# A change to a kernel

A Trainium2 kernel in raw Bass. Each change is traced through the code before it is run; then its result is given, and at the end why.

## The inputs

From the reference program:

~~~python
D_MODEL = 1024
BATCH = 1
SEQ = 512
DEPTH = 1
MEM_TOKENS = 256
N_MEM_HEADS = 4
DH_MEM = 128
MEM_WIDTH = N_MEM_HEADS * DH_MEM
N_DIFF_HEADS = 8
DH_DIFF = 64
DIFF_Q_WIDTH = N_DIFF_HEADS * 2 * DH_DIFF
DIFF_V_WIDTH = N_DIFF_HEADS * 2 * DH_DIFF
Q_BLOCK = 128
POOL_WINDOWS = (2, 4, 8, 16)
POOL_GROUPS = len(POOL_WINDOWS)
POOL_GROUP_WIDTH = 128
POOL_WIDTH = POOL_GROUPS * POOL_GROUP_WIDTH
N_BRANCHES = 3
IN_COLS = 2 * DIFF_Q_WIDTH + DIFF_V_WIDTH + POOL_WIDTH + MEM_WIDTH + N_BRANCHES * D_MODEL
D_FF = 2816
CONV_WIDTH = 3
NORM_EPS = 1e-6
DEPTH_2 = 2
GRID_W = 64
CTX_LEN = 256
HEAD_DIM = 64
ROPE_THETA = 10000.0
EPS = 1e-6
NEG_INF = -1e30
ATTN_SCALE = HEAD_DIM ** -0.5
A_HEADS = 8
A_KV_HEADS = 2
B_HEADS = 8
B_KV_HEADS = 2
B_WINDOW = 128
C_WIDTH = 512
C_CONV = 31
D_HEADS = 8
NA_KH = 8
NA_KW = 16
A_Q = A_HEADS * HEAD_DIM
A_KV = A_KV_HEADS * HEAD_DIM
B_Q = B_HEADS * HEAD_DIM
B_KV = B_KV_HEADS * HEAD_DIM
D_W = D_HEADS * HEAD_DIM
EVEN_IN = sum(EVEN_WIDTHS)
def setup_inputs(seed=0):
    out = dict(first_inputs(seed))
    for name, value in second_inputs(seed + 1).items():
        if name != "x":
            out[name + "_2"] = value
    return out
def setup_inputs(seed=0):
    import zlib
    import numpy as np
    out = dict(_drawn_inputs(seed))
    spreads = {}
    factors = {'lambda_k1': 3.181,
     'lambda_q2': 3.335,
     'norm_mem': 8.0,
     'conv_b': 3.311,
     'ctx_2': 5.928,
     'mod_b_2': 8.0,
     'norm_g_2': 8.0,
     'a_q_gain_2': 8.0,
     'a_k_gain_2': 8.0,
     'b_sink_2': 8.0,
     'c_dw_b_2': 42.828,
     'c_ln_g_2': 22.424,
     'c_ln_b_2': 57.481,
     'd_rpb_2': 8.0}
    for name, (base, spread) in spreads.items():
        noise = np.random.default_rng([zlib.crc32(name.encode()), seed]).standard_normal(out[name].shape)
        drawn = base * np.exp(spread * noise) if base else spread * noise
        out[name] = __import__('jax').numpy.asarray(drawn.astype(out[name].dtype))
    for name, factor in factors.items():
        out[name] = (out[name] * factor).astype(out[name].dtype)
    return out
~~~

## The kernel

This version passes the check below. Parts that the changes do not touch are left out, as marked.

~~~python
# ... lines 1 to 3 stand in the diff
import concourse.bass as bass
from concourse import mybir
from concourse.alu_op_type import AluOpType as ALU
F32 = mybir.dt.float32
F32R = mybir.dt.float32r
ACT = mybir.ActivationFunctionType
AX = mybir.AxisListType.X
P = 128
EPS = 1e-6
D_MODEL, SEQ, MEM, CTX = 1024, 512, 256, 256
DT = D_MODEL // P
NB = SEQ // P
CB = CTX // P
ALL = CTX + SEQ
# ... lines 18 to 23 left out
HEAD = 64
# ... lines 25 to 29 left out
MOD_COLS = 256
# ... lines 31 to 36 left out
    at, places = 0, {}
# ... lines 38 to 52 left out
def shape_tables():
# ... lines 54 to 76 left out
    q_col, k_col, _, used = near_columns()
# ... lines 78 to 91 left out
        self.at = {e: n + 1 for n, e in enumerate(self.events)}
# ... lines 93 to 96 left out
    def by(self, *event):
        event = event if len(event) > 1 else event[0]
        assert self.n < len(self.events) and self.events[self.n] == event, (self.name, event, self.events[self.n:self.n + 2])
        self.n += 1
        return self.sem, 1
ONE = lambda n: [1] * n
GATED_POOL = [1, 1, 2] * 4
JOBS = [("up_", ONE(4)), ("q", ONE(8)), ("k", ONE(8)), ("v", [0, 4] * 4), ("pg", GATED_POOL), ("qm", ONE(4)), ("km", ONE(4)),
# ... lines 105 to 109 left out
BY_ACT = dict(up_="-A-A", q="A" * 8, k="A" * 8, v="A" * 16, pg="AA--" * 4, qm="-A-A", km="-A-A", vm="-A-A", agt="AA--" * 4,
              mg="AA--" * 4, wo="A" * 8, dn="A" * 8, qA="AAAA", qB="AAAA", u0="--AA", u1="--AA", dq="AAAA", dk="AAAA",
              dv="A" * 12)
BY_DVE = dict(up_="D-D-", qm="D-D-", km="D-D-", vm="D-D-", qB="DDDD", wo2="D" * 8, u0="DD--", u1="DD--", cg="DDDD", wo3="D" * 8)
NORMS = ("h", "mem", "mix", "h2", "ffn", "hx0", "hx1", "c1", "final")
MOD_CHUNKS = 3 * D_MODEL // MOD_COLS
# ... lines 116 to 120 left out
def build(nc, a):
    PE, ACTE, DVE, POOL, SP = nc.tensor, nc.scalar, nc.vector, nc.gpsimd, nc.sync
# ... lines 123 to 125 left out
        at = base[0]
# ... lines 127 to 131 left out
    xT = sb("x_T", [P, DT, SEQ])
    hhi, hlo = sb("h_hi", [P, DT, SEQ], F32R), sb("h_lo", [P, DT, SEQ], F32R)
# ... lines 134 to 138 left out
    ones = sb("ones", [P, P])
# ... lines 140 to 145 left out
    modT = sb("mod_T", [P, 2, 24, 2])
# ... lines 147 to 160 left out
    def bank(b, n=512, off=0, parts=P):
        return ps[0:parts, b * 512 + off:b * 512 + off + n]
# ... lines 163 to 194 left out
    ahi, alo = put("a_hi", [P, DT, SEQ], F32R), put("a_lo", [P, DT, SEQ], F32R)
# ... lines 196 to 236 left out
    cT = nc.alloc_sbuf_tensor_at("ctx_T", [P, DT, CTX], F32, offset=R0)
# ... lines 238 to 307 left out
    for n, at in WORK_AT.items():
# ... lines 309 to 313 left out
    acc, asq = {}, {}
    for n, at in SUM_AT.items():
        put = region(at)
        acc[n] = put(f"sum_{n}", [P, SEQ])
        asq[n] = [put(f"sum_square_{n}{i}", [P, SEQ]) for i in range(2)]
# ... lines 319 to 327 left out
    first_chunk, n_chunks, chunk_last, round_after, n_tiles = {}, 0, [], {}, {}
    for job, ends in JOBS:
        first_chunk[job], u = n_chunks, 0
# ... lines 331 to 362 left out
    chunk_hi = signal("chunk_hi", range(n_chunks))
    chunk_lo = signal("chunk_lo", range(n_chunks))
    tile_done = signal("tile_done", [e for job, _ in JOBS for e in each(job, n_tiles[job])])
    freed_act = signal("freed_act", taken(BY_ACT))
    freed_dve = signal("freed_dve", taken(BY_DVE))
# ... lines 368 to 383 left out
    squared = signal("squared", [e for n in ("h2", "hx0", "layer", "c1", "final") for e in each(n, DT)])
    summed = signal("summed", [(n, t) for n in ("mix", "down", "layer", "c1", "final")
                               for t in range(n == "c1", DT - (n != "c1"))])
    last_square = signal("last_square", ("mix", "down"))
    h2_summed = signal("h2_summed", range(1, DT))
    cleared = signal("cleared", ["mix", "down", "layer", "final"])
    sqsum = signal("sqsum", [(n, t) for n in NORMS[2:] for t in (range(DT) if n == "hx0" else (DT - 1,))])
# ... lines 391 to 398 left out
    n_hi = signal("n_hi", [e for n in ("h", "mem") + applied for e in each(n, DT)])
    n_lo = signal("n_lo", [e for n in ("h", "mem") + applied for e in each(n, DT)])
    c_scaled = signal("c_scaled", range(DT))
# ... lines 402 to 407 left out
    qa_ctx_taken = signal("qa_ctx_taken", range(4))
    again_ctx_landed = nc.alloc_semaphore("ctx_again_landed")
    x_added = signal("x_added", each("mix", DT) + each("ffn", DT))
# ... lines 411 to 448 left out
    mod_set = signal("mod_set", mods)
# ... lines 450 to 542 left out
    def ring_bank(name, u):
        return BANK[name, u]
    def wait_bank(name, u):
        if BEFORE[name, u]:
            for s in EMPTIED[BEFORE[name, u]]:
                PE.wait_ge(*s)
# ... lines 549 to 562 left out
        return CTX if name in ("mem", "c0", "c1") else SEQ
# ... lines 564 to 567 left out
    FF = D_FF
    SOURCES = dict(
# ... lines 570 to 578 left out
        up=[c for i in range(FF // 256) for h in (0, FF) for c in at_cols(a["w_up"][0], h + 256 * i, h + 256 * i + 256)],
        dn=[c for t in range(8) for k in range(3)
            for c in at_cols(a["w_down"][0], P * t, P * t + P, P, 8 * k * P, min(8 * k + 8, FT) * P)],
        qA=at_cols(ev, 0, 512), qB=at_cols(ev, 1280, 1792), kA=at_cols(ev, 512, 640), vA=at_cols(ev, 640, 768), kB=at_cols(ev, 1792, 1920), vB=at_cols(ev, 1920, 2048),
        ag=at_cols(ev, 768, 1280), bg=at_cols(ev, 2048, 2560), wo2=at_cols(a["ev_w_out_2"][0], 0, 1024),
        u0=at_cols(od, 0, 256) + at_cols(od, 512, 768), u1=at_cols(od, 256, 512) + at_cols(od, 768, 1024),
        dq=at_cols(od, 1536, 2048), dk=at_cols(od, 2048, 2560), dv=at_cols(od, 2560, 3072), dg=at_cols(od, 3072, 3584),
        cg=at_cols(od, 1024, 1536), wo3=at_cols(a["od_w_out_2"][0], 0, 1024))
    CHUNKS = [c for job, _ in JOBS for c in SOURCES[job]]
# ... lines 588 to 644 left out
    def pool_squares():
        total = wdiag["h2"][:]
        for t in range(1, DT):
            POOL.wait_ge(*squared("h2", t))
            if t >= 2:
                POOL.wait_ge(*h2_summed(t - 1))
            POOL.tensor_tensor(total, total, wsq["h2"][t % 2][:], ALU.add).then_inc(*h2_summed.by(t))
# ... lines 652 to 654 left out
    def gpsimd_program():
        means = pool_windows()
        for c in range(n_chunks):
# ... lines 658 to 663 left out
            POOL.tensor_tensor(wlo[:, p, 0:n], raw[:, p, 0:n], f(whi[:, p, 0:n]), ALU.subtract).then_inc(*chunk_lo.by(c))
# ... lines 665 to 672 left out
            for at, heads_ in (("dq", (0, 1)), ("dk", (2, 3)), ("dg", (4, 5))):
                if c == first_chunk[at] + 2:
                    for head in heads_:
                        pool_bias(head)
            if 0 <= c - first_chunk["dg"] - 3 < 4:
                pool_gate_odd(c - first_chunk["dg"] - 3)
            if c == first_chunk["dg"] + 3:
                for head in (6, 7):
                    pool_bias(head)
    def chunk_views(c):
        _, kt, n = CHUNKS[c]
        return [t[:, c % PLACES, 0:kt * n].rearrange("p (k n) -> p k n", k=kt) for t in (whi, wlo)]
    def pair_views(c):
        assert c % 2 == 0
        return [t[:, c % PLACES:c % PLACES + 2, :].rearrange("p s (k n) -> p k s n", k=DT) for t in (whi, wlo)]
    def mm3(out, whi_, wlo_, xhi_, xlo_, first, last, flip=False):
        for n, (w, x) in enumerate(((wlo_, xhi_), (whi_, xlo_), (whi_, xhi_))):
# ... lines 690 to 695 stand in the diff
    def pe_tile(job, u, xs, hi, lo, kt, ready=None, order=None):
        b = ring_bank(job, u)
        wait_bank(job, u)
        for n, (xh, xl, tok_) in enumerate(xs):
            for i, k in enumerate(order or range(kt)):
                if ready:
                    ready(n, k)
                ins = mm3(bank(b + (1 if job == "vB" else 4) * n, tok_), hi[:, k], lo[:, k], xh[:, k, 0:tok_], xl[:, k, 0:tok_],
# ... lines 704 to 708 left out
        ins.then_inc(*tile_done.by(job, u))
        yield
    def pe_gemm(job, xs, ready=None, after_tile=None, first=0, order=None, tiles=None):
        for u in range(first, tiles or len(SOURCES[job])):
            c = first_chunk[job] + u
            PE.wait_ge(*chunk_lo(c))
            hi, lo = chunk_views(c)
            for _ in pe_tile(job, u, xs, hi, lo, DT, ready if u == 0 else None, order):
                yield
            if after_tile:
                after_tile(u)
    def pe_gated_branch(job, bx, kt, before_branch, ready):
        for j in range(4):
            c = first_chunk[job] + len(SOURCES[job]) // 4 * j
            for i in range(2):
                PE.wait_ge(*chunk_lo(c + i))
                hi, lo = chunk_views(c + i)
# ... lines 726 to 729 left out
            for i in range(2):
                n = c + 2 + (i if kt == DT else 0)
                PE.wait_ge(*chunk_lo(n))
                hi, lo = [w[:, :, (i * P if kt < DT else 0):(i * P if kt < DT else 0) + P] for w in chunk_views(n)]
                for _ in pe_tile(job, 4 * j + 2 + i, bx, hi, lo, kt, ready if j == i == 0 else None):
                    yield
    def pe_gemm_tokens(job, lhs, after_pair=None):
        for p in range(len(SOURCES[job]) // 2):
            c = first_chunk[job] + 2 * p
            PE.wait_ge(*chunk_lo(c + 1))
            hi, lo = pair_views(c)
# ... lines 741 to 751 left out
    def act_take(job, evict, long=lambda u: False):
# ... lines 753 to 759 left out
    def dve_take(job, evict, long=lambda u: False):
# ... lines 761 to 778 left out
    def act_copy(job, u, dst, src, scale=1.0):
        ACTE.wait_ge(*tile_done(job, u))
        ACTE.activation(dst, src, ACT.Copy, scale=scale).then_inc(*freed_act.by(job, u))
    def dve_copy(job, u, dst, src, scale=None):
# ... lines 783 to 787 left out
    def run(steps):
        for _ in steps:
            pass
    X = [(hhi, hlo, SEQ)]
# ... lines 792 to 798 left out
        dst, n, at, scale = T_COPIED[job]
# ... lines 800 to 804 left out
        dst, n, at, scale = T_COPIED[job]
# ... lines 806 to 809 left out
    def act_tokens(job, dst, every=False):
# ... lines 811 to 823 left out
    def pe_ctx_back(t):
        b, at = ctx_back_bank(t)
        for k in range(CB):
            ins = PE.transpose(bank(b, P, at + k * P), cin2[:, k, t * P:(t + 1) * P], ident[:])
        ins.then_inc(*fm_turned.by("c", t))
    def act_ctx_back(t):
        b, at = ctx_back_bank(t)
        ACTE.wait_ge(*fm_turned("c", t // 2 * 2 + 1))
        ACTE.activation(cT[:, t, :], bank(b, CTX, at), ACT.Copy).then_inc(*fm_act.by("c", t))
# ... lines 833 to 839 left out
    def act_token_to_split(name, hi, n, gain=None):
# ... lines 841 to 847 left out
    def dve_token_to_split(name, hi, lo, n, gain=None):
# ... lines 849 to 886 left out
    def pe_sum_of_sum(name, sum_, last):
        PE.wait_ge(*last)
        nb = tokens(name) // P
        for b in range(nb):
            ins = PE.matmul(bank(sum_bank(name), 1, b), sum_[:, b * P:(b + 1) * P], ones[:, 0:1], start=b == 0, stop=True,
                            skip_group_check=True)
        ins.then_inc(*sqsum.by(name, DT - 1))
    def pe_sum_and_last(name, of, waits):
        for n, (rows, wait) in enumerate(zip((acc[of], asq[of][(DT - 1) % 2]), waits)):
            PE.wait_ge(*wait)
            for b in range(NB):
                ins = PE.matmul(bank(7, 1, b), rows[:, b * P:(b + 1) * P], ones[:, 0:1], start=n == b == 0, stop=n == 1,
                                skip_group_check=True)
        ins.then_inc(*sqsum.by(name, DT - 1))
# ... lines 901 to 913 left out
    def pe_spread(name, b):
        PE.wait_ge(*rstd(name))
        nb = tokens(name) // P
        for k in range(nb):
            ins = PE.matmul(bank(b, P, k * P), statistics(name)[1][:, k:k + 1].to_broadcast([P, P]), ident[:])
        ins.then_inc(*spread.by(name))
# ... lines 920 to 925 left out
    def act_apply(name, hi, shift_of=None, beside=lambda t: None):
        n = tokens(name)
        to, of = orders(name)
        for t in range(DT):
            beside(t)
            ACTE.wait_ge(*n_scaled(name, t))
            if shift_of is None:
                ACTE.activation(hi[:, t, 0:n], wtmp[name][t % 3][:], ACT.Copy).then_inc(*n_hi.by(name, t))
            else:
                ACTE.activation(to(hi[:, t, 0:n]), of(wtmp[name][t % 3][:]), ACT.Identity,
                                bias=shift_of(t)).then_inc(*n_hi.by(name, t))
    def dve_apply(name, src, hi, lo, b, gain_of, shift_of=None):
        n = tokens(name)
        to, of = orders(name)
        def low(t):
            DVE.wait_ge(*n_hi(name, t))
            h = f(hi[:, t, 0:n])
            if shift_of is None:
                DVE.tensor_tensor(lo[:, t, 0:n], wtmp[name][t % 3][:], h, ALU.subtract).then_inc(*n_lo.by(name, t))
            else:
                DVE.scalar_tensor_tensor(to(lo[:, t, 0:n]), of(wtmp[name][t % 3][:]), shift_of(t), to(h), ALU.add,
                                         ALU.subtract).then_inc(*n_lo.by(name, t))
        DVE.wait_ge(*spread(name))
        for t in range(DT):
            if t >= 3:
                DVE.wait_ge(*n_lo(name, t - 3))
            DVE.scalar_tensor_tensor(wtmp[name][t % 3][:], src[:, t, :], gain_of(t), bank(b, n), ALU.mult,
                                     ALU.mult).then_inc(*n_scaled.by(name, t))
            if t:
                low(t - 1)
        low(DT - 1)
# ... lines 957 to 1030 left out
    def act_rms_of_rows(name, src, b, landed):
        rms_, _ = statistics(name)
# ... lines 1033 to 1120 left out
        for _ in range(4):
# ... lines 1122 to 1139 left out
        for _ in range(4):
# ... lines 1141 to 1150 left out
        for _ in range(4):
# ... lines 1152 to 1163 left out
    def pe_attention(x_, us, probs, probsT, before=lambda s: None):
        n = len(us)
        for s in range(n + 4):
# ... lines 1167 to 1177 left out
            if s < n:
# ... lines 1179 to 1182 left out
                for off, w, q_, k_ in u["scores"]:
                    ins = PE.matmul(ps[:, b * 512 + off:b * 512 + off + w], q_, k_, start=True, stop="added" not in u,
                                    skip_group_check="added" in u)
                for off, w, q_, k_ in u.get("added", ()):
                    ins = PE.matmul(ps[:, b * 512 + off:b * 512 + off + w], q_, k_, start=False, stop=True,
                                    skip_group_check=True)
# ... lines 1189 to 1205 left out
    def dve_attention(x_, us, probsT, scale=1.0, before=lambda s: None):
        n = len(us)
        for s in range(n + 4):
# ... lines 1209 to 1238 left out
            if 0 <= s - 2 < n:
                t, u = s - 2, us[s - 2]
                half = (u["n"] // P + 1) // 2 * P
                _, total, inv, esink = unit_stats(t)
# ... lines 1243 to 1254 left out
    def act_attention(x_, us, probs, probsT, scale=1.0, before=lambda s: None):
        n = len(us)
        for s in range(n + 4):
            if s < n:
                before(s)
            if 0 <= s - 1 < n:
                t, u, b = s - 1, us[s - 1], score_bank(x_, s - 1)
                neg_max, total, _, esink = unit_stats(t)
# ... lines 1263 to 1293 left out
        at, kinds = chained["dve"], mod_kinds(layer, m)
# ... lines 1295 to 1422 left out
    def act_gated_branch(job, after=lambda u: None, before_branch=lambda: None):
# ... lines 1424 to 1437 left out
    def dve_gated_branch(job, after=lambda u: None, before_branch=lambda: None):
# ... lines 1439 to 1538 left out
    def pe_branches():
        def before(s):
            if s == 0:
# ... lines 1542 to 1546 left out
                PE.wait_ge(*freed_dve("vm", 2))
        PE.wait_ge(*d_maxed(N_D - 1))
        PE.wait_ge(*d_copied(N_D - 1))
        at = pe_gated_branch("agt", [(ahi, alo, SEQ)], DT, lambda: pe_token_to_split(
            "ao", lambda t, k: qT[:, t, k * P:(k + 1) * P], DT, lambda t: head_scaled(t)),
            lambda n, k: PE.wait_ge(*ts_lo("ao", k)))
        for _ in range(5):
# ... lines 1554 to 1558 left out
    def act_branches():
# ... lines 1560 to 1562 left out
        at = act_gated_branch("agt", before_branch=lambda: act_token_to_split("ao", ahi, DT, subg))
        for _ in range(5):
            next(at)
        weave(at, act_attention("mem", mem_units, mprobs, mprobsT), 27, 20)
        def split(u):
            if u % 4 >= 2:
                t = u // 4 * 2 + u % 2
                if t == 0:
                    ACTE.wait_ge(*tile_done("agt", 15))
                ACTE.wait_ge(*mixed("mg", t))
                ACTE.activation(ahi[:, t, :], mixT[:, t, :], ACT.Copy, scale=0.5).then_inc(*mx_hi.by(t))
        run(act_gated_branch("mg", split, lambda: act_token_to_split("om", bhi, MEM_HEADS)))
    def dve_branches():
# ... lines 1576 to 1582 left out
        at = dve_gated_branch("agt", before_branch=lambda: dve_token_to_split("ao", ahi, alo, DT, subg))
        for _ in range(5):
            next(at)
        weave(at, dve_attention("mem", mem_units, mprobsT), 27, 20)
        def split(u):
            t = u // 4 * 2 + u % 2
            DVE.wait_ge(*mx_hi(t))
            DVE.scalar_tensor_tensor(alo[:, t, :], mixT[:, t, :], 0.5, f(ahi[:, t, :]), ALU.mult,
                                     ALU.subtract).then_inc(*mx_lo.by(t))
        run(dve_gated_branch("mg", split, lambda: dve_token_to_split("om", bhi, blo, MEM_HEADS)))
# ... lines 1593 to 1607 stand in the diff
            ins = PE.transpose(bank(ring_bank("x", t), P, k * P), xin2[:, k, t * P:(t + 1) * P], ident[:])
        ins.then_inc(*x_back.by(t))
    def act_mix():
        def evict(u):
            b = bank(ring_bank("wo", u))
            ACTE.wait_ge(*tile_done("wo", u))
            if u == DT - 1:
                ACTE.wait_ge(*summed("mix", u - 2))
                ACTE.activation(asq["mix"][u % 2][:], b, ACT.Square).then_inc(*last_square.by("mix"))
                ACTE.activation(yT[:, u, :], b, ACT.Copy).then_inc(*freed_act.by("wo", u))
                return
            ACTE.activation(yT[:, u, :], b, ACT.Copy)
            if u >= 2:
                ACTE.wait_ge(*summed("mix", u - 2))
            else:
                ACTE.wait_ge(*cleared("mix"))
            ACTE.activation(asq["mix"][u % 2][:], b, ACT.Square).then_inc(*freed_act.by("wo", u))
# ... lines 1625 to 1628 left out
        for t in range(DT):
            ACTE.wait_ge(*x_added("mix", t))
            ACTE.activation(hhi[:, t, :], xT[:, t, :], ACT.Identity, scale=col("norm_ffn_pre", t),
                            bias=zero1).then_inc(*n_hi.by("h2", t))
# ... lines 1633 to 1635 left out
            ACTE.activation(square[:], xT[:, t, :], ACT.Square).then_inc(*squared.by("h2", t))
# ... lines 1637 to 1640 left out
        ACTE.wait_ge(*spread("h2"))
        ACTE.activation(up_scale[:], bank(5), ACT.Copy).then_inc(*scale_set.by(0))
    def dve_mix():
        dve_clear("mix")
        for u in range(DT - 1):
            DVE.wait_ge(*freed_act("wo", u))
            dve_add_square("mix", u)
        dve_rstd("mix")
        DVE.wait_ge(*spread("mix"))
        for t in range(DT + 2):
            if t < DT:
                if t >= 2:
                    DVE.wait_ge(*x_added("mix", t - 2))
                dve_step(DVE.scalar_tensor_tensor(wtmp["mix"][t % 2][:], yT[:, t, :], col("norm_mix_post", t), bank(6),
                                                  ALU.mult, ALU.mult))
            if 1 <= t <= DT:
                DVE.wait_ge(dve_chain, chained["dve"] - (t < DT))
                DVE.wait_ge(*x_back(t - 1))
                DVE.tensor_tensor(xT[:, t - 1, :], bank(ring_bank("x", t - 1)), wtmp["mix"][(t - 1) % 2][:],
                                  ALU.add).then_inc(*x_added.by("mix", t - 1))
            if t >= 2:
                DVE.wait_ge(*n_hi("h2", t - 2))
                DVE.scalar_tensor_tensor(hlo[:, t - 2, :], xT[:, t - 2, :], col("norm_ffn_pre", t - 2),
                                         f(hhi[:, t - 2, :]), ALU.mult, ALU.subtract).then_inc(*n_lo.by("h2", t - 2))
        dve_rstd("h2")
        DVE.wait_ge(*scale_set(0))
    UP_FIRST = 3
    def pe_up_first():
        views = [chunk_views(first_chunk["up"] + u) for u in range(UP_FIRST)]
# ... lines 1670 to 1680 stand in the diff
    C_TURNS = {(20, 1): 0, (20, 3): 1, (20, 5): 2, (21, 1): 3, (21, 3): 4, (21, 5): 5, (22, 1): 6, (22, 3): 7}
    C_CHUNKS = {20: (0, 1, 2), 21: (3, 4, 5), 22: (6, 7)}
# ... lines 1683 to 1692 stand in the diff
            hi, lo = chunk_views(first_chunk["dn"] + c)
            if kk == 0:
                wait_bank("dn", u)
            for k in range(min(8, FT - 8 * kk)):
                kf = 8 * kk + k
                if u == 0:
                    PE.wait_ge(*ffn_lo(kf))
                ins = mm3(bank(ring_bank("dn", u)), hi[:, k, :], lo[:, k, :], fhi[:, kf, :], flo[:, kf, :], kf == 0,
                          kf == FT - 1)
                if (c, k) in C_TURNS:
                    pe_c_turn(C_TURNS[c, k])
# ... lines 1704 to 1717 stand in the diff
        else:
            PE.wait_ge(*c_scaled(t - 2))
        for k in range(CB):
            ins = PE.transpose(bank(6 + t % 2, P, k * P), cin[:, k, t * P:(t + 1) * P], ident[:])
        ins.then_inc(*c_turned.by(t))
    def pe_qa_ctx(u):
        c = first_chunk["qA"] + u
        PE.wait_ge(*chunk_lo(c))
        hi, lo = chunk_views(c)
        if u == 0:
            PE.wait_ge(*mod_set(1, MOD_LATE - 1))
        if u >= 2:
            PE.wait_ge(*qa_ctx_taken(u - 2))
        for k in range(DT):
            if u == 0:
                PE.wait_ge(*c_lo(k))
            ins = mm3(bank(4 + u % 2, CTX), hi[:, k, :], lo[:, k, :], chi[:, k, :], clo[:, k, :], k == 0, k == DT - 1)
            if k == DT - 1:
                ins.then_inc(*qa_ctx.by(u))
            yield
# ... lines 1738 to 1793 left out
    def act_c_rms():
        rms_, _ = statistics("c0")
# ... lines 1796 to 1825 left out
            DVE.wait_ge(*tile_done("up", n))
# ... lines 1827 to 1853 left out
        DVE.wait_ge(*tile_done("up", 43))
# ... lines 1855 to 1873 left out
    def shift(layer, cond_):
        return lambda t: modT[:, layer, t, cond_:cond_ + 1]
    def modulated_gain(layer, cond_):
        return lambda t: gsc[:, 2 * layer + cond_, t:t + 1]
# ... lines 1878 to 1882 left out
    def pe_rope(x_, n):
# ... lines 1884 to 1886 left out
        if x_ == "A":
            PE.wait_ge(*(freed_act("qA", n) if n < 4 else qk_ready("keys")))
            PE.wait_ge(*qk_ready("rotate"))
        turn = rotq if x_ == "A" and n < 4 else rotm
        PE.matmul(bank(ROPE_BANK[x_, n]), turn[:], ROPED[x_, n][:, CTX:]).then_inc(*rope_turned.by(x_, n))
    def dve_rope(x_, n):
# ... lines 1893 to 1905 left out
        DVE.tensor_tensor(s, s, w, ALU.add).then_inc(*roped.by(x_, n))
# ... lines 1907 to 1911 left out
    def act_keys_values(x_, u):
        job = "kv"[u] + x_
# ... lines 1914 to 1916 left out
        ACTE.wait_ge(*tile_done(job, 0))
        ACTE.activation(dst[:, CTX:], bank(b), ACT.Copy)
        ACTE.activation(dst[:, 0:CTX], bank(7 if job == "vB" else 4 + b, CTX), ACT.Copy).then_inc(*kv_taken.by(x_, u))
        act_round(first_chunk[job] + 3)
    def act_values(x_, b):
        ACTE.wait_ge(*v_turned(x_))
        for n in range(2):
            first, last = 4 * n, min(4 * n + 4, ALL // P)
# ... lines 1925 to 1955 stand in the diff
            if k == DT - 1:
                ins.then_inc(*tile_done.by("qA", u))
        for k in range(DT // 2):
# ... lines 1959 to 1964 stand in the diff
                pe_ctx_back(2 * u + 4)
                pe_ctx_back(2 * u + 5)
            for k in range(DT // 2, DT):
                PE.wait_ge(*n_lo("hx0", k))
# ... lines 1969 to 1982 left out
        def rope(n):
            PE.wait_ge(*(freed_act("qB", n) if n < 4 else kv_taken("B", 0)))
# ... lines 1985 to 1987 left out
        at = pe_gemm("vA", XC)
# ... lines 1989 to 1992 left out
        at = pe_gemm("kB", XC)
# ... lines 1994 to 1999 left out
        at = pe_gemm("qB", XC)
# ... lines 2001 to 2015 left out
        at = pe_gemm("vB", XC)
# ... lines 2017 to 2022 left out
        return pairs_
    def act_even_projections():
        def take_ctx(u):
            ACTE.wait_ge(*qa_ctx(u))
# ... lines 2027 to 2039 stand in the diff
                act_ctx_back(2 * u + 5)
            ACTE.wait_ge(*tile_done("qA", u))
            ACTE.activation(qT3["A"][:, u, CTX:], bank(ring_bank("qA", u)), ACT.Copy).then_inc(*freed_act.by("qA", u))
        run(act_take("qA", evict_a))
        ACTE.dma_start(band[:], a["t_band"]).then_inc(band_landed, 16)
        ACTE.wait_ge(*freed_act("qA", 3))
        for n in range(4):
            act_step(ACTE.activation(sq_tile[n][:], A_tiles[n], ACT.Square))
            act_after()
            ACTE.activation(A_tiles[n][:, 0:CTX], A_tiles[n][:, 0:CTX], ACT.Identity, scale=qgain,
# ... lines 2050 to 2053 left out
        ACTE.activation(qinv, bank(6, 48), ACT.Sqrt, bias=eps, scale=1.0).then_inc(*qk_rms.by("queries"))
# ... lines 2055 to 2062 left out
        at = act_take("qB", lambda u: act_copy("qB", u, qT3["B"][:, u, CTX:], bank(ring_bank("qB", u)), HEAD ** -0.5))
# ... lines 2064 to 2072 left out
    def dve_gains(layer):
        DVE.wait_ge(*mod_set(layer, (MOD_CHUNKS, MOD_LATE)[layer] - 1))
        for cn in range(2):
            g0 = places["norm_g_2"] + layer * DT
            ins = DVE.scalar_tensor_tensor(gsc[:, 2 * layer + cn, :], modT[:, layer, DT:2 * DT, cn], 1.0,
                                           cols[:, g0:g0 + DT], ALU.add, ALU.mult)
        ins.then_inc(*gains_set.by(layer))
    def dve_even_projections():
# ... lines 2081 to 2087 stand in the diff
        DVE.wait_ge(*qk_rms("queries"))
        dve_step(DVE.reciprocal(qinv, qinv))
        dve_after()
        DVE.tensor_scalar(qinv, qinv, -1.0, None, ALU.mult).then_inc(*qk_ready.by("queries"))
        DVE.wait_ge(*qk_rms("keys"))
# ... lines 2093 to 2096 left out
        at = dve_take("qB", lambda u: dve_copy("qB", u, qT3["B"][:, u, 0:CTX], bank(4 + ring_bank("qB", u), CTX),
# ... lines 2098 to 2107 left out
        at = 48 + 8 * (p % 4)
        return [small[:, at + j:at + j + 2] for j in (0, 2, 4, 6)]
    def turned_to(probsT, p, s, u, half):
        first, off = min(u["tiles"]), p % 2 * P + half * HEAD
# ... lines 2112 to 2118 left out
    def pe_scores(x_, p, u):
        for off, w, at in u["scores"]:
            for s in range(2):
                first = u["at"][s] + off
# ... lines 2123 to 2128 left out
    def pe_turn(x_, p, u, s, probs, last):
# ... lines 2130 to 2133 left out
        first = min(u["tiles"])
# ... lines 2135 to 2140 left out
    def pe_values(x_, g, us, probsT):
        u0, u1 = us[2 * g], us[2 * g + 1]
        first, second = set(u0["tiles"]), set(u1["tiles"])
# ... lines 2144 to 2148 left out
        for n, k in enumerate(tiles):
            lo, hi = 0 if k in first else P, 2 * P if k in second else P
# ... lines 2151 to 2157 left out
    def pe_pairs(x_, us, probs, probsT, before=lambda p: None, beside=lambda p: None):
# ... lines 2159 to 2174 left out
    def act_pairs(x_, us, probs, probsT, before=lambda p: None, beside=lambda p: None):
# ... lines 2176 to 2182 left out
        for p in range(n + 4):
# ... lines 2184 to 2188 left out
            if p < n:
                u = us[p]
                neg_max, total, _, esink = pair_stats(p)
# ... lines 2192 to 2207 left out
        at, n = u["at"][s], u["n"]
# ... lines 2209 to 2216 left out
    def dve_pairs(x_, us, probs, probsT, before=lambda p: None, beside=lambda p: None):
# ... lines 2218 to 2224 left out
        for p in range(n + 4):
# ... lines 2226 to 2232 left out
            if 1 <= p <= n:
                copy(p - 1, 0)
                u = us[p - 1]
                _, total, inv, esink = pair_stats(p - 1)
# ... lines 2237 to 2251 left out
        at = 48 + 16 * (g % 2)
# ... lines 2253 to 2315 left out
    def pe_even_gates():
        for i, (job, u) in enumerate(GATED):
            c = first_chunk[job] + u
            PE.wait_ge(*chunk_lo(c))
            hi, lo = chunk_views(c)
# ... lines 2321 to 2341 left out
        S = silu_t[i % 2]
# ... lines 2343 to 2390 left out
    def act_residual(job, name):
        def evict(u):
            ACTE.wait_ge(*(last_x("added") if (job, u) == ("wo2", DT - 1) else freed_dve(job, u)))
            if u == 0:
                ACTE.wait_ge(*cleared(name))
            if u >= 2:
                ACTE.wait_ge(*summed(name, u - 2))
            ACTE.activation(asq[name][u % 2][:], xT[:, u, :], ACT.Square).then_inc(*squared.by(name, u))
            if name == "final":
                ACTE.activation(xT[:, u, :], xT[:, u, :], ACT.Identity, scale=col("final_g_2", u),
                                bias=zero1).then_inc(*f_scaled.by(u))
        return act_take(job, evict)
    def dve_residual(job, name, layer, ctx):
        def evict(u):
            b = ring_bank(job, u)
            halves = (job, u) == ("wo2", DT - 1)
            DVE.wait_ge(*(last_x("product") if halves else tile_done(job, u)))
            new = bank(b), xT[:, u, :]
            if job == "wo3":
                new = strips(new[0]), grid(new[1])
# ... lines 2411 to 2417 stand in the diff
            ins.then_inc(*freed_dve.by(job, u))
            if u < DT - 1:
                DVE.wait_ge(*squared(name, u))
                dve_add_square(name, u)
# ... lines 2422 to 2435 left out
    def pe_even_out():
        first = first_chunk["wo2"]
        views = [chunk_views(first + u) for u in range(WO2_FIRST)]
        for k in range(DT):
            PE.wait_ge(*g_lo(*GATED[k]))
            for u, (hi, lo) in enumerate(views):
                b = ring_bank("wo2", u)
                if k == 0:
                    PE.wait_ge(*chunk_lo(first + u))
                    wait_bank("wo2", u)
                    if b + 4 == 6:
                        PE.wait_ge(*g_silu("bg", 3))
                mm3(bank(b), hi[:, k], lo[:, k], ghi[:, k, CTX:], glo[:, k, CTX:], k == 0, k == DT - 1)
                ins = mm3(bank(b + 4, CTX), hi[:, k], lo[:, k], ghi[:, k, 0:CTX], glo[:, k, 0:CTX], k == 0, k == DT - 1)
                if k == DT - 1:
                    ins.then_inc(*tile_done.by("wo2", u))
        late_product(WO2_FIRST - 1)
        run(pe_gemm("wo2", [(Tail(ghi, CTX), Tail(glo, CTX), SEQ), (Tail(ghi, 0), Tail(glo, 0), CTX)],
                    after_tile=late_product, first=WO2_FIRST, tiles=DT - 1))
        c, b = first + DT - 1, ring_bank("wo2", DT - 1)
        PE.wait_ge(*chunk_lo(c))
        hi, lo = chunk_views(c)
        wait_bank("wo2", DT - 1)
        for k in range(DT):
            ins = mm3(bank(b), hi[:, k], lo[:, k], ghi[:, k, CTX:], glo[:, k, CTX:], k == 0, k == DT - 1)
        ins.then_inc(*last_x.by("product"))
# ... lines 2462 to 2468 stand in the diff
            act_gated_high(i)
        act_round(first_chunk["wo2"] + 3)
        ACTE.preload_act_table(ACT.Sqrt)
        run(act_residual("wo2", "layer"))
    def dve_even_out():
# ... lines 2474 to 2477 left out
        done = dve_residual("wo2", "layer", 0, True)
        for u in range(DT):
# ... lines 2480 to 2482 left out
                        dve_mod_set(1, MOD_LATE + m - 1)
                    dve_weigh(1, MOD_LATE + m)
            if u == DT - 1:
                dve_mod_set(1, MOD_CHUNKS - 1)
# ... lines 2487 to 2508 stand in the diff
            hi, lo = views[u]
# ... lines 2510 to 2516 stand in the diff
        for u in range(U0_FIRST):
            for k in range(5, DT):
                PE.wait_ge(*n_lo("hx1", k))
                u0_step(u, k)
        run(pe_gemm("u0", X, first=U0_FIRST))
        pe_sum_of_sum("c1", wdiag["c1"], summed("c1", DT - 1))
        u1 = pe_gemm("u1", X)
        next(u1)
        next(u1)
        pe_spread("c1", 5)
        run(u1)
        run(pe_gemm("dq", X))
        run(pe_gemm("dk", XC, ready=lambda n, k: PE.wait_ge(*n_lo(("hx1", "c1")[n], k))))
        at = pe_gemm_tokens("dv", TOKENS["dv"])
        for _ in range(10):
# ... lines 2532 to 2546 left out
    def act_glu(i):
        job = f"u{i}"
        def evict(u):
            if u < 2:
                return
            ACTE.wait_ge(*tile_done(job, u))
            if i:
                ACTE.wait_ge(*glu_done(u - 2))
            ACTE.activation(utmp[u - 2][:], bank(ring_bank(job, u)), ACT.Tanh, scale=0.5).then_inc(*freed_act.by(job, u))
        return act_take(job, evict)
    def dve_glu(i):
        job = f"u{i}"
        def evict(u):
# ... lines 2560 to 2564 left out
            DVE.wait_ge(*freed_act(job, u))
            DVE.wait_ge(*freed_dve(job, u - 2))
# ... lines 2567 to 2571 left out
    def act_odd_projections():
# ... lines 2573 to 2575 left out
        ACTE.wait_ge(*product(1, MOD_CHUNKS - 1))
# ... lines 2577 to 2587 left out
        def evict_dq(u):
            ACTE.wait_ge(*tile_done("dq", u))
            for queries, at in outer_last(dqT[:, u, :]):
                ins = ACTE.activation(queries, bank(ring_bank("dq", u))[:, at], ACT.Copy, scale=HEAD ** -0.5)
            ins.then_inc(*freed_act.by("dq", u))
        run(act_take("dq", evict_dq))
        def evict_dk(u):
            b = ring_bank("dk", u)
            ACTE.wait_ge(*tile_done("dk", u))
            ACTE.activation(dkT[:, u, CTX:], bank(b), ACT.Copy)
            ACTE.activation(dkT[:, u, 0:CTX], bank(4 + b, CTX), ACT.Copy).then_inc(*freed_act.by("dk", u))
        run(act_take("dk", evict_dk))
# ... lines 2600 to 2606 stand in the diff
        run(dve_glu(0))
        dve_rstd("c1")
        dve_apply("c1", cT, chi, clo, 5, modulated_gain(1, 1), shift(1, 1))
        taps = dve_convolution()
        for _ in dve_glu(1):
            for _ in range(5):
                next(taps)
        run(taps)
    def dve_convolution():
        at = {}
        for pair in ((0, 1), (2, 3)):
            for n in range(CONV_TAPS):
                for t in pair:
# ... lines 2620 to 2631 left out
                    else:
                        DVE.scalar_tensor_tensor(yc[:, t, :], src, wcol, so_far_, ALU.mult, ALU.add).then_inc(*convolved.by(t))
                    yield
    def odd_pair(n, i):
# ... lines 2636 to 2638 left out
        at = [(0, 256, 0), (256, 256, CTX + i * P)] if inner else [(0, P, CTX), (P, P, CTX + 3 * P), (256, 256, 0)]
        first = 2 * P if inner else 0
# ... lines 2641 to 2692 left out
    def pe_odd_gates():
        for u in range(4):
            c = first_chunk["dg"] + u
            PE.wait_ge(*chunk_lo(c))
            hi, lo = chunk_views(c)
# ... lines 2698 to 2768 left out
        for queries, at in outer_last(dqT[:, u, :]):
# ... lines 2770 to 2773 left out
        for queries, at in outer_last(dqT[:, u, :]):
# ... lines 2775 to 2778 left out
        for queries, at in outer_last(dqT[:, u, :]):
# ... lines 2780 to 2858 left out
    def sync_program():
# ... lines 2860 to 2864 left out
        for c in range(PLACES, n_chunks):
            sp_chunk(c)
            if c == first_chunk["qB"]:
                SP.wait_ge(*tile_done("dn", 23))
# ... lines 2869 to 2873 left out
            if c == first_chunk["wo"] + 4:
                SP.wait_ge(*tile_done("mg", 15))
                SP.dma_start(xin2[:], a["x"][0].rearrange("(b p) d -> p b d", p=P)).then_inc(again_landed, 16)
        sp_end()
    def tensor_program():
        pe_first_projections()
# ... lines 2880 to 2887 stand in the diff
        pe_end()
    def scalar_program():
        act_start()
        act_first_projections()
# ... lines 2892 to 2946 left out
~~~

## The check

Each version is built for the chip and then run in the instruction-level simulator with its race detector on. The run must end, and the outputs must be finite and agree with the reference within bounds. A version can fail by a data race, a semaphore race, a deadlock, NaN or inf, wrong values, a read of memory that it has not written, or a refusal by the build. The simulator fills memory that was never written with NaN and refuses most reads of bytes that still belong to an earlier tile.

## Change 1, to the kernel above

~~~diff
--- before.py
+++ after.py
@@ -1,3 +1,4 @@
+import itertools
 import math
 from contextlib import contextmanager
 import numpy as np
@@ -690,6 +691,14 @@
             l, r = (x, w) if flip else (w, x)
             ins = PE.matmul(out, l, r, start=first and n == 0, stop=last and n == 2)
         return ins
+    def pe_high_first(job, views, name):
+        PE.wait_ge(*n_hi(name, 0))
+        for u, (hi, lo) in enumerate(views):
+            PE.matmul(bank(ring_bank(job, u)), lo[:, 0], hhi[:, 0, :], start=True, stop=False)
+            PE.matmul(bank(ring_bank(job, u)), hi[:, 0], hhi[:, 0, :], start=False, stop=False)
+        PE.wait_ge(*n_lo(name, 0))
+        for u, (hi, lo) in enumerate(views):
+            PE.matmul(bank(ring_bank(job, u)), hi[:, 0], hlo[:, 0, :], start=False, stop=False)
     def pe_idle(n, operand, b):
         for _ in range(n):
             PE.matmul(bank(b), operand[:, 0:P], operand[:, 0:SEQ])
@@ -1593,15 +1602,12 @@
     def pe_mix():
         run(pe_gemm("wo", [(ahi, alo, SEQ)], ready=lambda n, k: PE.wait_ge(*mx_lo(k))))
         PE.wait_ge(again_landed, 16)
+        pe_sum_and_last("mix", "mix", (summed("mix", DT - 2), last_square("mix")))
         pe_x_back(0)
+        pe_spread("mix", 6)
         pe_x_back(1)
-        PE.wait_ge(*freed_act("wo", 4))
-        pe_idle(3, ahi[:, 0, :], 0)
-        pe_sum_and_last("mix", "mix", (summed("mix", DT - 2), last_square("mix")))
-        pe_idle(7, ahi[:, 0, :], 0)
-        pe_spread("mix", 6)
         pe_x_back(2)
-        pe_idle(10, ahi[:, 0, :], 0)
+        pe_idle(6, ahi[:, 0, :], 0)
     def pe_x_back(t):
         wait_bank("x", t)
         for k in range(NB):
@@ -1670,11 +1676,14 @@
         for k in range(DT):
             if k + 3 < DT:
                 pe_x_back(k + 3)
+            if k == 0:
+                for u in range(UP_FIRST):
+                    PE.wait_ge(*chunk_lo(first_chunk["up"] + u))
+                    wait_bank("up", u)
+                pe_high_first("up", views, "h2")
+                continue
             PE.wait_ge(*n_lo("h2", k))
             for u, (hi, lo) in enumerate(views):
-                if k == 0:
-                    PE.wait_ge(*chunk_lo(first_chunk["up"] + u))
-                    wait_bank("up", u)
                 ins = mm3(bank(ring_bank("up", u)), hi[:, k], lo[:, k], hhi[:, k, :], hlo[:, k, :], k == 0, k == DT - 1)
                 if k == DT - 1:
                     ins.then_inc(*tile_done.by("up", u))
@@ -1683,10 +1692,16 @@
     def pe_ffn():
         pe_up_first()
         pe_sum_of_sum("h2", wdiag["h2"], h2_summed(DT - 1))
-        up = pe_gemm("up", X, first=UP_FIRST)
-        next(up)
-        pe_spread("h2", 5)
-        run(up)
+        c, b = first_chunk["up"] + UP_FIRST, ring_bank("up", UP_FIRST)
+        PE.wait_ge(*chunk_lo(c))
+        wait_bank("up", UP_FIRST)
+        hi, lo = chunk_views(c)
+        for k in range(DT):
+            ins = mm3(bank(b), hi[:, k], lo[:, k], hhi[:, k, :], hlo[:, k, :], k == 0, k == DT - 1)
+            if k == 0:
+                pe_spread("h2", 5)
+        ins.then_inc(*tile_done.by("up", UP_FIRST))
+        run(pe_gemm("up", X, first=UP_FIRST + 1))
         for c in range(24):
             u, kk = divmod(c, 3)
             PE.wait_ge(*chunk_lo(first_chunk["dn"] + c))
@@ -1704,14 +1719,13 @@
             ins.then_inc(*tile_done.by("dn", c))
             if c % 2 and 3 <= c < 3 + 2 * MOD_LATE:
                 pe_product(1, (c - 3) // 2)
-        run(pe_qa_ctx(0))
+        PE.wait_ge(*c_scaled(DT - 1))
         pe_sum_and_last("ffn", "down", (summed("down", DT - 2), last_square("down")))
-        at = pe_qa_ctx(1)
-        for _ in range(DT // 2):
-            next(at)
+        ctx_queries = itertools.chain(*[pe_qa_ctx(u) for u in range(4)])
+        next(ctx_queries)
+        next(ctx_queries)
         pe_spread("ffn", 6)
-        run(at)
-        run(pe_qa_ctx(2))
+        return ctx_queries
     def pe_c_turn(t):
         if t < 2:
             PE.wait_ge(*rows_normed(CB - 1))
@@ -1925,31 +1939,24 @@
             ins = ACTE.activation(v3[x_][:, first:last, :], bank(b + n, (last - first) * P).rearrange("p (k n) -> p k n", n=P),
                                   ACT.Copy)
         ins.then_inc(*v_taken.by(x_))
-    def pe_even_projections():
-        at = pe_qa_ctx(3)
+    def pe_even_projections(ctx_queries):
         views = [chunk_views(first_chunk["qA"] + u) for u in range(4)]
+        def queries_of_ctx(n):
+            for _ in range(n):
+                next(ctx_queries)
         for t in range(DT):
+            queries_of_ctx(1 if t else 6)
             PE.wait_ge(*squared("hx0", t))
             for b in range(NB):
                 ins = PE.matmul(bank(7, 1, b), wsq["hx0"][t % 2][:, b * P:(b + 1) * P], ones[:, 0:1],
                                 start=t == 0 and b == 0, stop=t == DT - 1, skip_group_check=True)
             ins.then_inc(*sqsum.by("hx0", t))
-            if t < 4:
-                next(at)
-                next(at)
+        queries_of_ctx(2)
+        pe_spread("hx0", 6)
+        queries_of_ctx(7)
         PE.wait_ge(again_ctx_landed, 16)
-        PE.wait_ge(*x_added("ffn", DT - 1))
-        pe_ctx_back(0)
-        pe_ctx_back(1)
-        PE.wait_ge(*qa_ctx_taken(2))
-        pe_ctx_back(2)
-        pe_ctx_back(3)
         for u in range(4):
             wait_bank("qA", u)
-        pe_idle(8, views[3][0].rearrange("p k n -> p (k n)"), 0)
-        PE.wait_ge(*qa_ctx_taken(3))
-        pe_spread("hx0", 5)
-        pe_idle(6, views[3][0].rearrange("p k n -> p (k n)"), 0)
         def qa_step(u, k):
             hi, lo = views[u]
             ins = mm3(bank(ring_bank("qA", u)), hi[:, k, :], lo[:, k, :], hhi[:, k, :], hlo[:, k, :], k == 0, k == DT - 1)
@@ -1959,6 +1966,14 @@
             PE.wait_ge(*n_lo("hx0", k))
             for u in range(4):
                 qa_step(u, k)
+            if k < 2:
+                queries_of_ctx(4)
+        PE.wait_ge(*n_hi("hx0", DT - 1))
+        pe_ctx_back(0)
+        pe_ctx_back(1)
+        PE.wait_ge(*qa_ctx_taken(2))
+        pe_ctx_back(2)
+        pe_ctx_back(3)
         for u in range(4):
             if u < 2:
                 PE.wait_ge(*fm_act("c", 2 * u + 1))
@@ -2027,13 +2042,15 @@
             ACTE.activation(qT3["A"][:, u, 0:CTX], bank(4 + u % 2, CTX), ACT.Copy).then_inc(*qa_ctx_taken.by(u))
         def ready(t):
             ACTE.wait_ge(*x_added("ffn", t))
-            if t in (3, 6):
-                take_ctx(t // 3 + 1)
-        take_ctx(0)
-        take_ctx(1)
+            if t == 3:
+                take_ctx(0)
         act_squares("hx0", xT, ready)
         act_rms("hx0", False)
-        act_apply("hx0", hhi, shift(0, 0), lambda t: act_ctx_back(t - 4) if t >= 4 else None)
+        take_ctx(1)
+        act_apply("hx0", hhi, shift(0, 0), lambda t: take_ctx(2) if t == 3 else None)
+        take_ctx(3)
+        for t in range(4):
+            act_ctx_back(t)
         def evict_a(u):
             if u < 2:
                 act_ctx_back(2 * u + 4)
@@ -2081,7 +2098,7 @@
         dve_gains(1)
         dve_rstd("hx0")
         DVE.wait_ge(*gains_set(1))
-        dve_apply("hx0", xT, hhi, hlo, 5, modulated_gain(0, 0), shift(0, 0))
+        dve_apply("hx0", xT, hhi, hlo, 6, modulated_gain(0, 0), shift(0, 0))
         DVE.wait_ge(rope_landed, 5 * 16)
         DVE.tensor_scalar(rotq[:], rotm[:], qgain, None, ALU.mult).then_inc(*qk_ready.by("rotate"))
         dve_rope("A", 0)
@@ -2411,7 +2428,7 @@
             ins = DVE.scalar_tensor_tensor(new[1], new[0], modT[:, layer, 16 + u, 0:1], new[1], ALU.mult, ALU.add)
             if halves:
                 ins.then_inc(*last_x.by("added"))
-                DVE.wait_ge(*tile_done(job, u))
+                return
             if ctx:
                 ins = DVE.scalar_tensor_tensor(cT[:, u, :], bank(4 + b, CTX), modT[:, layer, 16 + u, 1:2], cT[:, u, :],
                                                ALU.mult, ALU.add)
@@ -2462,7 +2479,20 @@
         late_product(DT - 1)
         for k in range(DT):
             ins = mm3(bank(b + 4, CTX), hi[:, k], lo[:, k], ghi[:, k, 0:CTX], glo[:, k, 0:CTX], k == 0, k == DT - 1)
+            if k == 4:
+                pe_layer_sums()
         ins.then_inc(*tile_done.by("wo2", DT - 1))
+    def pe_layer_sums():
+        PE.wait_ge(*mod_set(1, MOD_CHUNKS - 2))
+        PE.wait_ge(*summed("layer", DT - 2))
+        for b in range(NB):
+            PE.matmul(bank(7, 1, b), acc["layer"][:, b * P:(b + 1) * P], ones[:, 0:1], start=b == 0, stop=False,
+                      skip_group_check=True)
+        PE.wait_ge(*squared("layer", DT - 1))
+        for b in range(NB):
+            ins = PE.matmul(bank(7, 1, b), asq["layer"][(DT - 1) % 2][:, b * P:(b + 1) * P], ones[:, 0:1], start=False,
+                            stop=True, skip_group_check=True)
+        ins.then_inc(*sqsum.by("hx1", DT - 1))
     def act_even_out():
         ACTE.wait_ge(*p_attended("E", 23))
         for i in range(EARLY, len(GATED)):
@@ -2487,22 +2517,11 @@
             next(done)
     U0_FIRST = 3
     def pe_odd_projections():
-        PE.wait_ge(*mod_set(1, MOD_CHUNKS - 2))
-        PE.wait_ge(*summed("layer", DT - 2))
-        for b in range(NB):
-            PE.matmul(bank(7, 1, b), acc["layer"][:, b * P:(b + 1) * P], ones[:, 0:1], start=b == 0, stop=False,
-                      skip_group_check=True)
-        PE.wait_ge(*squared("layer", DT - 1))
-        for b in range(NB):
-            ins = PE.matmul(bank(7, 1, b), asq["layer"][(DT - 1) % 2][:, b * P:(b + 1) * P], ones[:, 0:1], start=False,
-                            stop=True, skip_group_check=True)
-        ins.then_inc(*sqsum.by("hx1", DT - 1))
         views = [chunk_views(first_chunk["u0"] + u) for u in range(U0_FIRST)]
         for u in range(U0_FIRST):
             PE.wait_ge(*chunk_lo(first_chunk["u0"] + u))
             wait_bank("u0", u)
-        pe_idle(10, views[0][0].rearrange("p k n -> p (k n)"), 0)
-        pe_spread("hx1", 5)
+        pe_spread("hx1", 4)
         PE.wait_ge(*mod_set(1, MOD_CHUNKS - 1))
         pe_idle(6, views[0][0].rearrange("p k n -> p (k n)"), 0)
         def u0_step(u, k):
@@ -2510,7 +2529,8 @@
             ins = mm3(bank(ring_bank("u0", u)), hi[:, k], lo[:, k], hhi[:, k, :], hlo[:, k, :], k == 0, k == DT - 1)
             if k == DT - 1:
                 ins.then_inc(*tile_done.by("u0", u))
-        for k in range(5):
+        pe_high_first("u0", views, "hx1")
+        for k in range(1, 5):
             PE.wait_ge(*n_lo("hx1", k))
             for u in range(U0_FIRST):
                 u0_step(u, k)
@@ -2600,7 +2620,11 @@
         run(act_tokens("dv", dvt, True))
     def dve_odd_projections():
         dve_rstd("hx1")
-        dve_apply("hx1", xT, hhi, hlo, 5, modulated_gain(1, 0), shift(1, 0))
+        u = DT - 1
+        DVE.wait_ge(*tile_done("wo2", u))
+        DVE.scalar_tensor_tensor(cT[:, u, :], bank(4 + ring_bank("wo2", u), CTX), modT[:, 0, 16 + u, 1:2], cT[:, u, :],
+                                 ALU.mult, ALU.add).then_inc(*freed_dve.by("wo2", u))
+        dve_apply("hx1", xT, hhi, hlo, 4, modulated_gain(1, 0), shift(1, 0))
         dve_squares_summed("c1")
         DVE.memset(uT[:, :, 0:PADC], 0.0)
         dve_step(DVE.memset(uT[:, :, PADC + SEQ:], 0.0))
@@ -2880,8 +2904,7 @@
         pe_diff_stage()
         pe_branches()
         pe_mix()
-        pe_ffn()
-        run(pe_even_projections())
+        run(pe_even_projections(pe_ffn()))
         pe_even_out()
         run(pe_odd_projections())
         pe_odd_out()
~~~

### Trace

1. Hunks in order.
 - `itertools` import.
 - `pe_high_first`: splits the k=0 products of several tiles into high-input and low-input parts.
 - `pe_mix`: the bank 7 sum and bank 6 spread move earlier, idles shrink, and `freed_act("wo", 4)` goes.
 - `pe_up_first`: k=0 uses the helper.
 - `pe_ffn`: tile up 3 is written out with `pe_spread("h2", 5)` inside. After dn comes `c_scaled(DT - 1)`, then the ffn sum, then a chained generator of four context query tiles.
 - `pe_even_projections`: generator steps are spread over the loops, the hx0 spread goes to bank 6, and `pe_ctx_back` comes later.
 - ACT: `take_ctx` and `act_ctx_back` move.
 - DVE: hx0 apply reads bank 6.
 - wo2 tile 7: its context half moves to `dve_odd_projections`. The layer sums enter its second loop.
 - hx1 spread and apply use bank 4; u0 uses the helper.
 - `tensor_program` passes the generator on.

2. Does `pe_high_first` compute the same sum? `mm3` at k=0 gives lo·hhi, hi·hlo, hi·hhi with start on the first. The helper gives lo·hhi with `start=True`, then hi·hhi, and after `n_lo(name, 0)` hi·hlo, both with start false. Each tile has its own ring bank, so another tile's start clears none of its bits. Later k values pass `k == 0` as False, and k=7 stops and increments. The up path uses `continue` after k=0; the u0 path runs `range(1, 5)` and then 5..7. All eight k values appear once. Reads of `hhi[:, 0]` follow `n_hi`, and reads of `hlo[:, 0]` follow `n_lo`.

3. Mix: does the removed `freed_act("wo", 4)` leave the idle on bank 0 unguarded? The sum first waits on `summed("mix", DT - 2)`. DVE makes that after `freed_act("wo", 6)`, which covers wo 4. The idle still follows `pe_x_back(2)`, where an idle on bank 0 stood before. Bank 6 is written after `rstd("mix")`, which needs the sum, so wo tiles 0..6 are free by then. `x_back(1)` is needed by DVE only after the spread. `pe_up_first` now calls `wait_bank` before `n_lo("h2", 0)`. Those releases depend on evictions of earlier tiles, not on up, so no cycle shows.

4. Up 3: `pe_spread("h2", 5)` falls after k=0 of an open group. It waits on `rstd("h2")`, fed by the sum issued just before, and nothing there needs up 3. Its bank differs unless the ring puts up 3 in bank 5. The old code also wrote at least part of tile 3 before that spread. `tile_done.by("up", 3)` follows 0..2 in order.

5. The end of ffn: bank 7 was used by `pe_c_turn` for odd t (`6 + t % 2`). The new `c_scaled(DT - 1)` orders the last read of banks 6 and 7 before the sum. The old order also had `mod_set(1, MOD_LATE - 1)` ahead of the sum, and now that wait comes in generator step 1. If a mod product sat in bank 7, that would matter. The c turns already write banks 6 and 7 at c=20..22 without that wait, while the query tiles in banks 4 and 5 carry it. The product banks are not printed.

6. Generator count. Each `pe_qa_ctx` has 8 yields, 32 in all. `pe_ffn` takes 2. The t loop takes 6 at t=0 and 1 each for t=1..7, reaching 15. Two more give 17, the spread follows, and 7 more give 24. The k=0 and k=1 steps take 4 each, ending at 32. No `next` runs past the end.

7. Do those steps deadlock with ACT? `qa_ctx(0)` fires at step 8, before PE waits on `squared("hx0", 0)`. ACT takes it at t=3. Steps 9..15 of tile 1 have no take wait. Step 17 opens tile 2 and waits on `qa_ctx_taken(0)`, which is met. `qa_ctx(1)` fires at step 16, and ACT takes it after `act_rms`. The spread needs ACT's rms and DVE's rstd, both fed by the finished sums.
 Tile 2 ends at step 24. ACT takes it at t=3 of apply, and n_hi 0..2 do not need it. Step 25 waits on `qa_ctx_taken(1)`, which comes before apply. Tile 3 ends at step 32 after `n_lo("hx0", 1)`. `take_ctx(3)` follows the whole apply. The takes run 0,1,2,3, the order of the events.

8. Bank 6 for hx0: its previous holder is the ffn spread. `rstd("hx0")` comes after every `x_added("ffn", t)`, so those reads are over. Next, `pe_ctx_back(0)` lost its wait on `x_added("ffn", DT - 1)`, which suggests it writes bank 6. The replacement `n_hi("hx0", DT - 1)` implies `n_scaled` 7, DVE's last read of bank 6. Turns 2 and 3 keep `qa_ctx_taken(2)`. ACT writes back 0..3, then 4 and 5 in `evict_a(0)`. PE issues 4 and 5 after `fm_act("c", 1)`. No cycle.

9. Query tiles 2 and 3 now read chi and clo while hx0 apply writes `wtmp["hx0"]`, hhi and hlo. hhi and hlo have their own `sb` allocations. The offsets of chi and wtmp are not printed, so a hidden overlap stays possible. The writes into cT come after `qa_ctx(3)`, so that pair is ordered.

10. wo2 tile 7: `return` after `last_x.by("added")` skips only the context half and its `freed_dve`. The adding of squares runs for u < 7 only. PE fires `last_x` product, issues `late_product(7)`, then halfway through the second loop waits on `summed("layer", 6)` and `squared("layer", 7)`. ACT needs only `last_x("added")` and earlier sums, and DVE does not need `tile_done("wo2", 7)` before that, so the old wait is properly gone.
 The sums write bank 7 inside an open group in bank b+4. The test `b + 4 == 6` fits a ring of 0, 1, 2, which would make tile 7 use banks 1 and 5. Start on bank 7 would then clear nothing of it. BANK itself is unseen.

11. hx1: DVE runs rstd, waits for tile_done and reads that ctx bank before it waits for the spread. Bank 4's wo2 tile 6 data was freed before `summed("layer", 6)`. PE also passes `wait_bank("u0", u)` first. If that includes `freed_dve("wo2", 7)`, DVE issues it before waiting for the spread, so it is reachable. The increment order in freed_dve is wo2 7, then u0, as listed.
 DVE reads cT[:, 7] again in `dve_apply("c1", cT, ...)`, only after the hx1 apply's many waits, including `n_lo` of later DVE instructions. The c1 spread in bank 5 is far later.

12. Weighing: no certain fault is found. The riskiest new access is the reuse of bank 6 by `pe_ctx_back(0)` after the hx0 spread, closed by `PE.wait_ge(*n_hi("hx0", DT - 1))`. What is left is unseen placement: chi against `wtmp["hx0"]`, and the product banks. Either would show as a data race. The forecast is a pass.

Verdict before the run: it passes the check (chance of passing: 79 in 100).

### Result

The version failed with a data race.

~~~text
RaceCondition: Single-core race (core 0)
READ(w_lo_51) without proper synchronization with prior op WRITE(w_lo_51) which is Pool instruction #205, but this READ is only synchronized with Pool instructions through #204.
Prior Instruction I-1194 :  PL TensorTensor wait:S[chunk_hi]>=160 out=[dt.float32r@w_lo_51_set+3072:[[4096, 128], [1, 1024]]] in=[dt.float32@w_raw_49_set+3072:[[4096, 128], [1, 1024]], dt.float32@w_hi_50_set+3072:[[4096, 128], [1, 1024]]] op=AluOpType.subtract  update:S[chunk_lo]++1
Current Instruction I-6759 :  PE Matmult out=[dt.float32@ps_set+1536:[[4096, 128], [1, 512]]] in=[dt.float32r@h_hi_53_set:[[4096, 128], [1, 512]], dt.float32r@w_lo_51_set+3072:[[4096, 128], [1, 128]]] start_tensor_calc=True stop_tensor_calc=False tile_size=(128, 128) tile_position=(0, 0) 
~~~

## Trying a fix

The matmul reads w_lo at element 3072, place 3, into ps at 1536, bank 3, with h_hi tile 0: likely `qa_step(3, 0)`. The prior write is Pool #205, which waits for chunk_hi>=160, so it is chunk 159. PE is synchronized only through #204. Only `pe_qa_ctx(3)` waits for `chunk_lo(first_chunk["qA"] + 3)`, at its first step. The change takes 2 + 6 + 7 + 2 + 7 = 24 generator steps before the loop over k, exactly three tiles of 8. Step 25, with that wait, follows all four k=0 calls of `qa_step`. The old loop over t started this generator earlier. The repair must order all four views before their first reader. Waiting beside `wait_bank("qA", u)` does this and keeps the new interleaving. The other new readers, up 0 to 3 and u0, wait for their chunks.

~~~diff
--- before.py
+++ after.py
@@ -1957,4 +1957,5 @@
         PE.wait_ge(again_ctx_landed, 16)
         for u in range(4):
+            PE.wait_ge(*chunk_lo(first_chunk["qA"] + u))
             wait_bank("qA", u)
         def qa_step(u, k):
~~~

Each qA view is now ordered after its low write, which itself follows the high write, before `qa_step` reads it. No event or increment changes. The old order waited for the same chunk before the hx0 sums, and place 3 is released by the dn tiles, so a new cycle is unlikely. A second fault may still show in what follows this point: the bank 6 turns, the query tile 3 inputs, or the late wo2 and hx1 reordering, whose bank tables are not printed. Chance of passing: 84 in 100.

The patched version passed the check.

The run confirms the cause; no chip ran the patched version. The patch cures the fault. It gives up only the matmuls of k=0 for tiles 0 to 2 ahead of chunk 3's wait; the waits for their own chunks repeat earlier ones. The forecast says the old order waited "before the hx0 sums": the first `next(at)` came after the sum for t=0. That the dn tiles release place 3 is a guess at left-out lines.

## Why change 1 failed

The deciding rule is the Trainium skill's, in "Trainium Architecture — The Big Picture": engines run in parallel and synchronize only through semaphores, so a data dependency across engines needs a wait. PE may read a weight chunk only after Pool's subtraction into `wlo` has raised `chunk_lo`. Before the change, two `next(at)` for each t < 4 ran `pe_qa_ctx(3)` to its end, its wait included, ahead of every `qa_step`. In the failing version nothing printed stops a chip's PE from loading that place before Pool has written it, so wrong weights are possible there (not run).

The trace in hindsight. Step 6 had the right count, "7 more give 24", and step 7 looked at step 25. Between them they checked that the generator does not run out, that PE does not deadlock with ACT and DVE, and that the takes keep the order of the events. Neither asked which other wait sits in step 25, and the direct matmuls on `views[3]` were never traced. It was assumed without a check that the weights in `views` were ready.

The printed `for u in range(4): wait_bank("qA", u)` had no `chunk_lo`, while `pe_up_first` and `pe_odd_projections` have one for each view. Setting those beside the count of 24 would have shown the hole.

Step 9 looked for the risk in `chi` against `wtmp`, and step 12 ranked the bank 6 reuse first. Step 12 also said that only unseen placement was left, which is false: the missing wait can be found in the printed code. The patched version keeps both unchanged and passes. The checks in steps 2 and 8 stand.

To carry over. When a generator's steps are moved later, list every wait inside them and find which other instructions relied on it. Here, code that reads `views[u]` directly needs a `chunk_lo` wait for that chunk, or for a later one as in `pe_gemm_tokens`, ahead of its first matmul.
